# A change to a kernel

A Trainium2 kernel in raw Bass. Each change is traced through the code before it is run; then its result is given, and at the end why.

## The inputs

From the reference program:

~~~python
D_MODEL = 1024
BATCH = 1
SEQ = 1024
DEPTH = 1
HEAD_DIM = 64
GDN_HEADS = 6
GDN_DIM = GDN_HEADS * HEAD_DIM
GDN_CONV = 4
GDN_CHUNK = 64
NSA_HEADS = 6
NSA_KV_HEADS = 2
NSA_GROUP = NSA_HEADS // NSA_KV_HEADS
NSA_DIM = NSA_HEADS * HEAD_DIM
NSA_KV_DIM = NSA_KV_HEADS * HEAD_DIM
CMP_STRIDE = 16
CMP_LEN = 2 * CMP_STRIDE
SEL_BLOCK = 64
SEL_TOPK = 8
WINDOW = 512
Q_BLOCK = 128
CONV_CH = 256
CONV_WIDTH = 31
MIX_DIM = GDN_DIM + NSA_DIM + CONV_CH
D_FF = 2816
FFN_CONV = 3
ROPE_THETA = 10000.0
EPS = 1e-6
NEG = -1e30
FORCE = 1e4
SPLIT_SIZES = (GDN_DIM, GDN_DIM, GDN_DIM, GDN_DIM, GDN_HEADS, GDN_HEADS,
               NSA_DIM, NSA_KV_DIM, NSA_KV_DIM, NSA_KV_DIM, NSA_KV_DIM, NSA_KV_DIM, NSA_KV_DIM,
               3 * NSA_HEADS, 2 * CONV_CH)
IN_DIM = sum(SPLIT_SIZES)
kernel_name = "hybrid_gdn_nsa_conformer_block"
_drawn_inputs = setup_inputs
def setup_inputs(seed: int = 0) -> dict:
    key = jax.random.key(seed)
    ks = jax.random.split(key, 26)
    f32 = jnp.float32
    nrm = lambda k, shape, sc: jax.random.normal(k, shape, f32) * sc
    gain = lambda k, n: 1.0 + 0.05 * jax.random.normal(k, (DEPTH, n), f32)
    dt = jnp.exp(jax.random.uniform(ks[10], (DEPTH, GDN_HEADS), f32, math.log(1e-3), math.log(1e-1)))
    return {
        "x": jax.random.normal(ks[0], (BATCH, SEQ, D_MODEL), f32),
        "positions": (jnp.arange(SEQ, dtype=jnp.int32)[None, :]
                      + jax.random.randint(ks[1], (BATCH, 1), 0, SEQ, dtype=jnp.int32)),
        "norm_mix_pre": gain(ks[2], D_MODEL),
        "norm_mix_post": gain(ks[3], D_MODEL),
        "norm_ffn_pre": gain(ks[4], D_MODEL),
        "norm_ffn_post": gain(ks[5], D_MODEL),
        "w_in": nrm(ks[6], (DEPTH, D_MODEL, IN_DIM), D_MODEL ** -0.5),
        "w_out": nrm(ks[7], (DEPTH, MIX_DIM, D_MODEL), MIX_DIM ** -0.5),
        "gdn_conv_w": nrm(ks[8], (DEPTH, GDN_CONV, 3 * GDN_DIM), GDN_CONV ** -0.5),
        "gdn_a_log": jnp.log(jax.random.uniform(ks[9], (DEPTH, GDN_HEADS), f32, 1.0, 16.0)),
        "gdn_dt_bias": dt + jnp.log(-jnp.expm1(-dt)),
        "gdn_norm_g": gain(ks[11], HEAD_DIM),
        "nsa_cmp_wk": nrm(ks[12], (DEPTH, CMP_LEN, HEAD_DIM, HEAD_DIM), (CMP_LEN * HEAD_DIM) ** -0.5),
        "nsa_cmp_wv": nrm(ks[13], (DEPTH, CMP_LEN, HEAD_DIM, HEAD_DIM), (CMP_LEN * HEAD_DIM) ** -0.5),
        "nsa_cmp_pe_k": nrm(ks[14], (DEPTH, CMP_LEN, HEAD_DIM), 0.02),
        "nsa_cmp_pe_v": nrm(ks[15], (DEPTH, CMP_LEN, HEAD_DIM), 0.02),
        "cc_dw_w": nrm(ks[16], (DEPTH, CONV_WIDTH, CONV_CH), CONV_WIDTH ** -0.5),
        "cc_dw_b": nrm(ks[17], (DEPTH, CONV_CH), 0.02),
        "cc_ln_g": gain(ks[18], CONV_CH),
        "cc_ln_b": nrm(ks[19], (DEPTH, CONV_CH), 0.02),
        "ffn_w_up": nrm(ks[20], (DEPTH, D_MODEL, 2 * D_FF), D_MODEL ** -0.5),
        "ffn_conv_w": nrm(ks[21], (DEPTH, FFN_CONV, 2 * D_FF), FFN_CONV ** -0.5),
        "ffn_w_down": nrm(ks[22], (DEPTH, D_FF, D_MODEL), D_FF ** -0.5),
    }
def setup_inputs(seed=0):
    import zlib
    import numpy as np
    out = dict(_drawn_inputs(seed))
    spreads = {}
    factors = {'nsa_cmp_pe_k': 22.322, 'nsa_cmp_pe_v': 4.584, 'cc_dw_b': 3.027, 'cc_ln_b': 5.28}
    for name, (base, spread) in spreads.items():
        noise = np.random.default_rng([zlib.crc32(name.encode()), seed]).standard_normal(out[name].shape)
        drawn = base * np.exp(spread * noise) if base else spread * noise
        out[name] = __import__('jax').numpy.asarray(drawn.astype(out[name].dtype))
    for name, factor in factors.items():
        out[name] = (out[name] * factor).astype(out[name].dtype)
    return out
~~~

## The kernel

This version passes the check below. Parts that the changes do not touch are left out, as marked.

~~~python
import math
from contextlib import ExitStack
import numpy as np
import concourse.bass as bass
from concourse import mybir
F32 = mybir.dt.float32
BF16 = mybir.dt.bfloat16
I32 = mybir.dt.int32
F32R = mybir.dt.float32r
ACT = mybir.ActivationFunctionType
ALU = mybir.AluOpType
AX = mybir.AxisListType
P = 128
S = 1024
D = 1024
NT = S // P
# ... lines 17 to 21 left out
NH = 6
KV = 2
GRP = NH // KV
# ... lines 25 to 27 left out
SLC = 64
NSLC = S // SLC
TOPK = 8
WINDOW = 512
# ... lines 32 to 34 left out
NF = DFF // P
EPS = 1e-6
FORCE = 1e4
NEG = -1e30
# ... lines 39 to 62 left out
    def view(self, at, shape, dtype=F32):
        words = int(np.prod(shape)) // (2 if dtype == BF16 else 1)
        v = self.arena[:, at:at + words]
        if dtype != F32:
            v = v.bitcast(dtype)
        if len(shape) > 1:
            names = " ".join(f"d{i}" for i in range(len(shape)))
            v = v.rearrange(f"p ({names}) -> p {names}", **{f"d{i}": n for i, n in enumerate(shape)})
        return v
def bc(ap, dim, n):
    v = ap.unsqueeze(dim)
    shape = list(v.shape)
    shape[dim] = n
    return v.broadcast_to(shape)
class Count:
    def __init__(self, sem):
        self.sem, self.n = sem, 0
    def up(self, ins):
        ins.then_inc(self.sem, 1)
        self.n += 1
        return ins
    def settle(self, eng):
        eng.wait_ge(self.sem, self.n)
SPLIT_W = 1.0 / 64
def inv_freq():
    return (1.0 / (np.float32(THETA) ** (np.arange(0, HD, 2, dtype=np.float32) / np.float32(HD)))).astype(np.float32)
PC_GMIX, PC_GFFN, PC_GCONV, PC_CCW, PC_CCB, PC_LNG, PC_LNB, PC_GNG = 0, 8, 16, 52, 114, 116, 118, 120
# ... lines 90 to 120 left out
    for t, kind, kv in GROUPS:
# ... lines 122 to 133 left out
    at, places, after = 0, [], []
# ... lines 135 to 161 left out
ORDER = (
# ... lines 163 to 173 left out
MIX = [next(_next[name]) for name in ORDER]
# ... lines 175 to 194 left out
UP_ORDER = (
# ... lines 196 to 214 left out
    "h4.16 t0.15 l1.17 s3.16 k6.16 c0.15 l4.16 h3.16 v1.15 l3.16 d18 a2.16 k7.16 s5.17 a5.16 h5.17 v0.15 h2.17 l5.17 k1.17 s6.17 y15 "
    "l2.17 s7.17 h6.17 t1.16 l6.17 p15 h7.17 h1.18 a3.16 l7.17 x15 h4.17 c1.16 t0.16 l1.18 s3.17 k6.17 l4.17 c0.16 h3.17 v1.16 l3.17 "
    "d19 a2.17 k7.17 s5.18 a5.17 h5.18 v0.16 h2.18 l5.18 k1.18 s6.18 y16 l2.18 s7.18 h6.18 t1.17 l6.18 p16 h7.18 h1.19 a3.17 l7.18 "
    "x16 h4.18 c1.17 t0.17 l1.19 s3.18 k6.18 l4.18 c0.17 h3.18 v1.17 l3.18 d20 a2.18 k7.18 s5.19 a5.18 h5.19 v0.17 h2.19 l5.19 k1.19 "
    "s6.19 y17 l2.19 s7.19 h6.19 t1.18 l6.19 a3.18 p17 h7.19 h1.20 l7.19 h4.19 c1.18 x17 t0.18 l1.20 s3.19 k6.19 l4.19 c0.18 h3.19 "
    "v1.18 l3.19 d21 a2.19 k7.19 s5.20 a5.19 h5.20 v0.18 h2.20 l5.20 k1.20 s6.20 y18 l2.20 s7.20 h6.20 t1.19 l6.20 a3.19 p18 h7.20 "
    "h1.21 l7.20 h4.20 c1.19 x18 t0.19 l1.21 s3.20 k6.20 l4.20 c0.19 h3.20 v1.19 l3.20 k7.20 a2.20 e0 a5.20 s5.21 h2.21 e2 v0.19 "
    "h5.21 l2.21 k1.21 s6.21 y19 l5.21 s7.21 h6.21 t1.20 l6.21 a3.20 p19 h7.21 h4.21 l7.21 c1.20 t0.20 x19 l4.21 s3.21 k6.21 c0.20 "
    "h3.21 i0 l3.21 e1 a2.21 f0 v0.20 i1 g0 k7.21 v1.20 y20 a5.21 i2 p20 f1 t1.21 g1 j0 j1 x20 f2 a3.21 c1.21 t0.21 g2 v1.21 c0.21 "
    "v0.21 y21 p21 "
)
# ... lines 226 to 231 stand in the diff
    "kc_hi": ("rope_arg", 2),
    "kc_lo": ("pool_own", 4),
    "qk_in1": ("w_gate", 128),
    "wo_mm": ("cm_done", 18),
    "v_tp": ("h_tp", 8),
# ... lines 237 to 306 left out
def build(nc, a, out, scratch, qkv_mid, act_mid, tri_mid, inv_mid, invt_mid):
    ctx = ExitStack()
    with ctx:
        sem_names = {}
        def sem(name):
            if name not in sem_names:
                sem_names[name] = ctx.enter_context(nc.semaphore(name))
            return sem_names[name]
        def late(name, value=0):
            early, base = LATE[name]
            return sem(early), base + value
        arena_at = -(-nc.sbuf_base // 32) * 32
        arena = ctx.enter_context(nc.sbuf_tensor("arena", [P, 53200], F32))
        R = Regions(arena)
# ... lines 321 to 323 left out
        def rounded(name, at, shape):
            return shaped(nc.alloc_sbuf_tensor_at(name, [P, math.prod(shape)], F32R, offset=arena_at + 4 * at), shape)
        def plain(name, at, shape):
            return shaped(nc.alloc_sbuf_tensor_at(name, [P, math.prod(shape)], F32, offset=arena_at + 4 * at), shape)
        psum = ctx.enter_context(nc.psum_tensor("psum", [P, 8, 512], F32))
# ... lines 329 to 362 left out
        kT = rounded("kT", 32864, [2 * KV, S])
# ... lines 364 to 374 left out
        def small(shape, dtype=F32):
            words = int(np.prod(shape))
            if dtype == BF16:
                words = (words + 1) // 2
            v = R.view(at[0], shape, dtype)
            at[0] += words
            assert at[0] <= 53200
            return v
# ... lines 383 to 391 left out
        ident = small([P])
# ... lines 393 to 407 left out
        pos_f = small([NT + 1])
        lnst = small([NT, 6])
        lnag = small([NT, 2])
        lnr = small([NT])
        ones_c = small([1])
        gng = small([1])
# ... lines 414 to 421 stand in the diff
        scored = small([4, NSLC])
        small([-at[0] % 8])
        kcs = rounded("kcs", at[0], [KV, CH])
        small([KV, CH])
        ss, rs = small([12]), small([12])
        ss2, rs2 = small([GH]), small([GH])
        cmx, csum = small([NH]), small([NH])
        nmx, psums, coef = small([2]), small([2 * NH]), small([NH])
# ... lines 430 to 436 stand in the diff
        def mix1(shape, dtype=F32):
            w = int(np.prod(shape)) // (2 if dtype == BF16 else 1)
            v_ = R.view(m1[0], shape, dtype)
            m1[0] += w
            return v_
        m2 = [42336]
        def mix2(shape, dtype=F32):
            w = int(np.prod(shape)) // (2 if dtype == BF16 else 1)
            v_ = R.view(m2[0], shape, dtype)
            m2[0] += w
            return v_
        Umask = mix1([CH])
        SL = mix1([P])
# ... lines 450 to 456 stand in the diff
        m1[0] = 8192
        ctok = R.view(46176, [NT, CCH])
        mix = plain("mix", 0, [KD, S])
        cact = mix[:, 6:8]
        mix_q = rounded("mix_q", 0, [KD, S])
        mixp_at = (40960, 29696, 30720, 31744)
        mix_p = [rounded(f"mix_p{c}", w, [KD, P]) for c, w in enumerate(mixp_at)]
        mixp_of = lambda t: (0, 1, 2, 3, 1, 2, 3, 1)[t]
        qn, kn, MIc, kg0, qg, vt0 = [mix1([GH, HD]) for _ in range(6)]
        kTn = mix1([3, P])
        LTc1 = mix1([GH, CH])
# ... lines 468 to 505 left out
        qstk = [mix2r(f"qstk{kv}", [GRP, P]) for kv in range(KV)]
# ... lines 507 to 605 left out
        def conf_normal(v):
            v.wait_ge(sem("cc_rs"), 1)
# ... lines 608 to 617 left out
        def conf_spread(act):
            act.wait_ge(sem("cc_ag"), NT)
            act.activation(lnr, lnag[:, :, 1], ACT.Ln, bias=eps_c).then_inc(sem("cc_rt"), 1)
            act.wait_ge(sem("cc_rt"), 1)
            act.activation(lnr, lnr, ACT.Exp, scale=-0.5).then_inc(sem("cc_rs"), 1)
        def conf_act(act):
            act.wait_ge(sem("cc_bk"), 1)
            act.wait_ge(sem("cm_done"), NU_CM)
            for c in range(2):
                act.activation(cact[:, c], x_ps[c], ACT.Silu, scale=pcol[:, PC_LNG + c:PC_LNG + c + 1],
# ... lines 628 to 634 stand in the diff
            if step in nsa_p3:
                return 3, sem("n_p3m"), sem("n_p3"), nsa_p3.index(step)
            return 6, sem("n_ptm"), sem("n_pt"), pt_use(step)
        def nt_turned(eng, step):
            _, turned, _, u = nt_at(step)
            eng.wait_ge(turned, u + 1)
        def probs(u):
            t, kind, _ = GROUPS[u // GRP]
            k0, k1 = key_blocks(t, kind)
            return R.view(p_area + p_at[u], [(k1 - k0) * P])
        def s_use(t, kind, h):
            return 2 * NH * t + NH * (1 - kind) + h
        s_banks = []
        for t, kind, _ in GROUPS:
            k0, k1 = key_blocks(t, kind)
# ... lines 650 to 652 left out
        def s_psum(u, n):
            return psum[:, s_banks[u][0]:s_banks[u][-1] + 1, :].rearrange("p a b -> p (a b)")[:, 0:n]
# ... lines 655 to 713 left out
        def mixer_constants(pool, own, part):
            def fill(m, value):
                own.up(pool.memset(m, value))
            def keep(m, pattern, base, cm, fill_, op=ALU.is_ge):
                own.settle(pool)
                own.up(pool.affine_select(out=m, in_=m, compare_op=op, fill=fill_, base=base, pattern=pattern, channel_multiplier=cm))
            if part == 0:
                fill(ones_c, 1.0)
                fill(tri, 1.0)
                keep(tri, [[1, NSLC], [-1, NSLC]], 0, 0, 0.0, ALU.is_gt)
                for m in (maskD, Ucum, SL, XTc[:, 0]):
                    fill(m, 0.0)
# ... lines 726 to 747 stand in the diff
                        cur = 2 * (4 + i) + half
                        for c0, c1, value in ((0, 1, FORCE), (cur - 1, cur + 1, FORCE), (cur + 1, NSLC, -1.0)):
# ... lines 750 to 759 stand in the diff
                rows = LO if part == 1 else HI
                keep(maskD[rows], [[1, CH]], 0, -1, NEG)
                keep(Umask[rows], [[1, CH]], 0, -1, 0.0)
                fill(Ucum[rows, rows], 1.0)
                fill(SL[rows, rows], 1.0)
                keep(Ucum[rows, rows], [[1, CH]], 0, -1, 0.0)
                keep(SL[rows, rows], [[-1, CH]], 0, 1, 0.0, ALU.is_gt)
                fill(half_ones[rows.start // CH][rows], 1.0)
# ... lines 768 to 780 left out
        def mixer_pool(pool, inv):
# ... lines 782 to 799 left out
            def B1(t, c):
# ... lines 801 to 804 left out
                pool.tensor_tensor(Sbd, Sbd, bc(EGL[:, t, c], 2, P), ALU.mult).then_inc(sem("b_dec"), 1)
            def A3a(t):
                if t:
                    pool.wait_ge(sem("g_D"), t)
                pool.tensor_tensor(Drhs, bc(Umask, 1, GH), bc(graw[:, GH * t:GH * t + GH], 2, CH), ALU.mult).then_inc(sem("g_drhs"), 1)
                pool.wait_ge(sem("g_DT"), t + 1)
                pool.tensor_tensor(DTb, DTc, bc(beta[:, GH * t:GH * t + GH], 2, CH), ALU.mult).then_inc(sem("g_DTb"), 1)
# ... lines 812 to 833 left out
            def Nc1(t):
                if t == 0:
                    pool.wait_ge(sem("n_pcn"), 1)
                    pool.affine_select(out=csc, in_=csc, compare_op=ALU.is_ge, fill=0.0, base=-(CLEN - 1),
                                       pattern=[[0, NH], [-STRIDE, CH]], channel_multiplier=1).then_inc(sem("n_pc0"), 1)
            def add(t, n):
                if n == 0:
                    pool.wait_ge(sem("n_ot"), t + 1)
                else:
                    pool.wait_ge(sem("n_pt"), pt_use(("Nb", t, 0)) + 1)
                pool.tensor_tensor(oacc, oacc, otmp, ALU.add).then_inc(sem("n_acc"), 1)
            def Nc3(t):
                add(t, 0)
            def Nb(t, kind):
# ... lines 848 to 871 left out
        def mixer_act(act):
# ... lines 873 to 885 left out
            def I3():
                act.wait_ge(sem("kcT_mm"), 1)
                act.activation(kcs.rearrange("p k c -> p (k c)"), psum[:, 2, 256:256 + KV * CH], ACT.Copy).then_inc(sem("kcT_out"), 1)
            def I4():
                act.wait_ge(sem("vc_mm"), 1)
                act.wait_ge(sem("kc_zero"), 2)
                for kv, rows in enumerate(ck_rows):
                    vc = psum[rows, 3, HD:2 * HD]
                    for p in range(kv, kv + 2):
                        act.activation(vcbd[rows, p, HD * kv:HD * kv + HD], vc, ACT.Copy).then_inc(sem("vc_out"), 1)
                    act.activation(cv[rows], vc, ACT.Copy).then_inc(sem("vc_out"), 1)
# ... lines 897 to 902 left out
            def A1s(t):
                act.wait_ge(sem("g_ss"), t + 1)
                act.activation(rs, ss, ACT.Ln, bias=eps_c).then_inc(sem("g_ln"), 1)
                act.wait_ge(sem("g_ln"), t + 1)
                act.activation(rs, rs, ACT.Exp, scale=-0.5).then_inc(sem("g_rs"), 1)
            def A1b(t):
                act.wait_ge(sem("g_v"), t + 1)
                act.activation(flat(vt[t % 2]), psum[:, 0, 0:GDIM], ACT.Copy).then_inc(sem("g_vt"), 1)
            def A2a(t):
                act.wait_ge(sem("g_t1"), t + 1)
                act.activation(kTn, psum[:, 1, 0:GDIM].rearrange("p (h c) -> p h c", h=3), ACT.Copy).then_inc(sem("g_kT"), 1)
            def A2b(t):
                act.wait_ge(sem("g_t2"), 2 * t + 2)
                act.activation(flat(qT), psum[:, 1, 0:GDIM], ACT.Copy).then_inc(sem("g_qT"), 1)
# ... lines 917 to 919 left out
            def A4(t):
                act.wait_ge(sem("g_uwm"), 2 * t + 1)
                act.activation(flat(uu[t % 2]), psum[:, 0, 0:GDIM], ACT.Copy).then_inc(sem("g_uw"), 1)
                act.wait_ge(sem("g_uwm"), 2 * t + 2)
                act.activation(nwq[t % 2][:, :, 0:4:3], psum[:, 1, 0:GDIM].rearrange("p (h c d) -> p h c d", h=3, c=2), ACT.Copy, scale=-1.0).then_inc(sem("g_uw"), 1)
            def C1(t, c):
# ... lines 926 to 930 left out
                act.activation(flat(on)[rows], psum[rows, 2, 0:GDIM], ACT.Copy).then_inc(sem("c_oc"), 1)
                act.activation(flat(sq2)[rows], psum[rows, 2, 0:GDIM], ACT.Square).then_inc(sem("c_sq"), 1)
            def C1s(t):
                act.wait_ge(sem("c_ss"), t + 1)
                act.activation(rs2, ss2, ACT.Ln, bias=eps_c, scale=1.0 / HD).then_inc(sem("c_ln"), 1)
                act.wait_ge(sem("c_ln"), t + 1)
                act.activation(rs2, rs2, ACT.Exp, scale=-0.5).then_inc(sem("c_rs"), 1)
            def Nq(t, kv):
                act.wait_ge(sem("n_ptm"), pt_use(("Nq", t, kv)) + 1)
                act.activation(qstk[kv].rearrange("p g c -> p (g c)"), psum[:, 6, 0:GDIM], ACT.Copy).then_inc(sem("n_pt"), 1)
            def Nc1(t):
                act.wait_ge(sem("n_csc"), t + 1)
                act.activation(flat(csc), flat(csc), ACT.Exp).then_inc(sem("n_cex"), 1)
            def Nc2(t):
                u = pt_use(("Nc2", t))
# ... lines 946 to 953 stand in the diff
                n = (k1 - k0) * P
                act.wait_ge(sem("n_mx"), u + 1)
                if p_after[u] is not None:
# ... lines 957 to 963 stand in the diff
                bank, _, done, _ = nt_at(("NT",) + of)
                act.activation(pt[x % 2].rearrange("p g c -> p (g c)"), psum[:, bank, 0:GDIM], ACT.Copy).then_inc(done, 1)
            def Nu(t, kind, kv):
                rows = (LO, HI)[kv]
                act.wait_ge(sem("n_om"), GROUPS.index((t, kind, kv)) + 1)
                for tok in (LO, HI):
                    act.activation(ot[rows, :, tok], psum[tok, 7, 0:GDIM // 2].rearrange("p (g c) -> p g c", g=GRP), ACT.Copy)\
                        .then_inc(late("n_ou")[0], 1)
            def No(t):
                act.wait_ge(sem("n_ptm"), pt_use(("No", t)) + 1)
                tok = slice(t * P, (t + 1) * P)
                act.activation(mix[:, 3:6, tok], psum[:, 6, 0:GDIM].rearrange("p (h c) -> p h c", h=3), ACT.Copy).then_inc(sem("n_pt"), 1)
            def WO(c):
# ... lines 977 to 979 left out
                if c == 2:
                    act.wait_ge(sem("n_sm"), 2 * NH * NT)
# ... lines 982 to 988 left out
                act.activation(wo_p[c], WO_IN[c], ACT.Copy, scale=1.0 - SPLIT_W).then_inc(late("wo_hi")[0], 1)
            def WM(t):
                if t:
                    act.wait_ge(sem("c_m"), 2 * NT)
                else:
                    act.wait_ge(sem("n_ptm"), pt_use(("Nq", NT - 1, 1)) + 1)
                mix_split_hi(act, t)
            run(dict(I0=I0, I2=I2, I3=I3, I4=I4, WO=WO, WM=WM, A1a=A1a, A1s=A1s, A1b=A1b, A2a=A2a, A2b=A2b, A3a=A3a, A4=A4, C1=C1, C1s=C1s, Nq=Nq, Nc1=Nc1, Nc2=Nc2,
                     Nidx=Nidx, Nx=Nx, NT=NT_, Nu=Nu, No=No))
        def mixer_dve(v):
# ... lines 999 to 1005 left out
            def I1():
                v.wait_ge(sem("kc_mm"), 1)
                v.wait_ge(sem("kc_zero"), 2)
                for tab, dst in ((cos_t, ck_cos), (sin_t, ck_sin)):
                    for rows in ck_rows:
                        v.tensor_tensor(dst[rows].rearrange("p (c d) -> p c d", d=32), psum[rows, 3, 0:HD].rearrange("p (c d) -> p c d", d=32),
                                        bc(tab[rows, NT], 1, 2), ALU.mult).then_inc(sem("kc_mul"), 1)
# ... lines 1013 to 1016 left out
            def A1r(t):
                v.wait_ge(sem("g_sq"), 2 * t + 2)
                v.tensor_reduce(ss, sq, AX.X, ALU.add).then_inc(sem("g_ss"), 1)
            def A1n(t):
# ... lines 1021 to 1023 left out
                v.scalar_tensor_tensor(out=qn, in0=psum[:, 0, 0:GDIM].rearrange("p (h d) -> p h d", h=GH), scalar=HD ** -0.5,
                                       in1=bc(rs[:, 0:GH], 2, HD), op0=ALU.mult, op1=ALU.mult).then_inc(sem("g_n"), 1)
# ... lines 1026 to 1043 left out
            def X(t):
# ... lines 1045 to 1065 left out
            def C1r(t):
                v.wait_ge(sem("c_sq"), 2 * t + 2)
                v.tensor_reduce(ss2, sq2, AX.X, ALU.add).then_inc(sem("c_ss"), 1)
            def C1n(t):
# ... lines 1070 to 1073 left out
                v.tensor_tensor(on, on, bc(rs2, 2, HD), ALU.mult).then_inc(sem("c_on"), 1)
            def C2(t):
# ... lines 1076 to 1084 left out
            def Nc1(t):
# ... lines 1086 to 1088 left out
                if t:
                    v.wait_ge(sem("n_ptm"), pt_use(("Nc2", t - 1)) + 1)
                else:
                    v.wait_ge(sem("cc_act"), 2)
                v.tensor_tensor(csc, ps, bc(cmx, 2, CH), ALU.subtract).then_inc(sem("n_csc"), 1)
            def Nc1b(t):
# ... lines 1095 to 1097 left out
                v.tensor_tensor(csc, csc, bc(csum, 2, CH), ALU.mult).then_inc(sem("n_pcn"), 1)
            def Nc3(t):
# ... lines 1100 to 1102 left out
                v.tensor_tensor(otmp, heads(psum[:, 7, 0:GDIM]), bc(gates[:, t, :, 0], 2, HD), ALU.mult).then_inc(sem("n_ot"), 1)
            def Nr(t, kv, part):
                i4 = t - 4
                of_i, of_j = bc(imp, 1, NSLC), bc(imp, 2, NSLC)
                if part == 0:
# ... lines 1108 to 1110 left out
                    then(v.tensor_reduce(pg[:, 1:1 + CH], pcs, AX.X, ALU.add))
                    then(v.tensor_reduce(imp, pg[:, 1:1 + CH].rearrange("p (j i) -> p j i", i=4), AX.X, ALU.add))
# ... lines 1113 to 1115 left out
                    then(v.tensor_tensor(imp, imp, forced[:, i4], ALU.add))
                elif part == 2:
                    then(v.tensor_tensor(cmpe, of_i, of_j, ALU.is_equal))
                    then(v.tensor_tensor(cmpe, cmpe, tri, ALU.mult))
                    then(v.tensor_tensor(cmpg, of_i, of_j, ALU.is_gt))
                else:
# ... lines 1122 to 1136 stand in the diff
                then(v.tensor_tensor(coef, coef, gates[:, t, :, 1 + kind], ALU.mult))
                v.wait_ge(sem("n_ptm"), pt_use(("Nb", t, kind)) + 1)
                if kind and t:
                    v.wait_ge(sem("n_ptm"), pt_use(("No", t - 1)) + 1)
                elif kind == 0:
                    v.wait_ge(sem("n_acc"), 2 * t + 1)
                grouped = lambda ap: ap.rearrange("p (k g) d -> p k g d", k=KV)
                v.tensor_tensor(grouped(oacc if kind else otmp), psum[:, 6, 0:GDIM].rearrange("p (g k d) -> p k g d", g=GRP, k=KV),
                                grouped(bc(coef, 2, HD)), ALU.mult).then_inc(sem("n_pt"), 1)
# ... lines 1146 to 1153 left out
        def mixer_pe(pe):
# ... lines 1155 to 1172 left out
            def I2():
                pe.wait_ge(*late("kc_lo", 1))
                pe.wait_ge(sem("gp_exp"), 6)
                pe.transpose(psum[:, 2, 256:256 + KV * CH], kctf, ident).then_inc(sem("kcT_mm"), 1)
# ... lines 1177 to 1223 left out
            def per_chunk(out, lhs, rhs, start=True):
                for h in range(GH):
                    for rows in (LO, HI):
                        ins = pe.matmul(out[rows, h * CH:(h + 1) * CH], lhs[rows, h], rhs[rows, h], start=start, stop=True,
                                        skip_group_check=True)
                return ins
            def A3a(t):
# ... lines 1231 to 1234 left out
                pe.matmul(o, SL, Drhs, start=False, stop=True, skip_group_check=True).then_inc(sem("g_D"), 1)
# ... lines 1236 to 1252 left out
            def X(t):
# ... lines 1254 to 1291 left out
            def B3(t, c):
# ... lines 1293 to 1295 left out
                for h in range(GH):
                    ins = pe.matmul(psum[O_AT[c], 2, h * CH:(h + 1) * CH], QTc[t % 2][rows, h], vn[rows, h], start=False, stop=True,
                                    skip_group_check=True)
                ins.then_inc(sem("b_o"), 1)
            def C2(t):
# ... lines 1301 to 1303 left out
            def pt_free(step):
                u = pt_use(step)
                if u:
                    pe.wait_ge(sem("n_pt"), u)
            def Nq(t, kv):
# ... lines 1309 to 1314 left out
                ins.then_inc(sem("n_ptm"), 1)
            def Nc1(t):
                pe.wait_ge(sem("n_pt"), pt_use(("Nq", t, 1)) + 1)
                if t:
                    pe.wait_ge(sem("n_exp"), 2 * NH * t)
# ... lines 1320 to 1326 left out
            def Nc2(t):
                pt_free(("Nc2", t))
                pe.wait_ge(sem("n_pc0"), 1) if t == 0 else pe.wait_ge(sem("n_pcn"), t + 1)
                for p in range(3):
                    ins = pe.transpose(psum[:, 6, p * P:(p + 1) * P], csc.rearrange("p h c -> p (h c)")[:, p * P:(p + 1) * P], ident)
                ins.then_inc(sem("n_ptm"), 1)
            def Nc3(t):
                u = pt_use(("Nc2", t))
                pe.wait_ge(sem("n_pt"), u + 1)
                if t == 0:
                    pe.wait_ge(sem("vcbd_in"), 32)
                pe.wait_ge(*late("n_ou", 2 * (4 * t + 2)))
# ... lines 1339 to 1350 stand in the diff
                kv, g = divmod(h, GRP)
                if u % (2 * NH) == 0:
# ... lines 1353 to 1376 stand in the diff
                bank, turned, done, n = nt_at(step)
                if step == nsa_p3[0]:
                    pe.wait_ge(sem("kc_mul"), 4)
                    pe.wait_ge(sem("vc_out"), 6)
                if n:
                    pe.wait_ge(done, n)
                u = s_use(t, kind, GRP * kv)
                pe.wait_ge(sem("n_exp"), u + GRP)
                k0, _ = key_blocks(t, kind)
                for g in range(GRP):
                    ins = pe.transpose(psum[:, bank, g * P:(g + 1) * P], probs(u + g)[:, (b - k0) * P:(b - k0 + 1) * P], ident)
                ins.then_inc(turned, 1)
            def NV(t, kind, kv, b):
# ... lines 1390 to 1393 left out
                k0, k1 = key_blocks(t, kind)
# ... lines 1395 to 1404 left out
            def Nb(t, kind):
                pt_free(("Nb", t, kind))
                pe.wait_ge(*late("n_ou", 2 * (GROUPS.index((t, kind, 1)) + 1)))
                for g in range(GRP):
                    ins = pe.transpose(psum[:, 6, g * P:(g + 1) * P], ot[:, g], ident)
                ins.then_inc(sem("n_ptm"), 1)
            def No(t):
                pt_free(("No", t))
                pe.wait_ge(sem("n_acc"), 2 * t + 2)
                for p in range(3):
                    ins = pe.transpose(psum[:, 6, p * P:(p + 1) * P], flat(oacc)[:, p * P:(p + 1) * P], ident)
                ins.then_inc(sem("n_ptm"), 1)
            def WP(t, k):
                if t == k == 0:
# ... lines 1419 to 1425 stand in the diff
            act.wait_ge(sem("cc_act"), 2)
            if t >= 4:
                act.wait_ge(*late("wo_mm", max(x for x in range(t) if mixp_of(x) == mixp_of(t)) + 1))
            act.activation(mix_p[mixp_of(t)], mix[:, :, t * P:(t + 1) * P], ACT.Copy, scale=SPLIT_W).then_inc(sem("mx_hi"), 1)
        def mix_split_lo(v, t):
            v.wait_ge(sem("mx_hi"), t + 1)
# ... lines 1432 to 1434 left out
        def wout_product(pe, t, ks, first, last):
# ... lines 1436 to 1455 left out
        def wout_loads(sp):
            sp.wait_ge(sem("g_v"), NT)
            sp.wait_ge(sem("n_ptm"), pt_use(("Nq", NT - 1, 1)) + 1)
# ... lines 1459 to 1462 left out
            sp.wait_ge(sem("n_sm"), 2 * NH * NT)
# ... lines 1464 to 1474 left out
            sp.wait_ge(sem("n_ptm"), pt_use(("No", NT - 1)) + 1)
# ... lines 1476 to 1488 left out
        def wout_act(act):
            def W1(t):
                act.wait_ge(*late("wo_mm", t + 1))
                act.activation(mix_p[mixp_of(t)].rearrange("p k c -> p (k c)"), wm_ps[WM_SLOT[t]], ACT.Square,
                               accum_out=wss[:, t:t + 1]).then_inc(late("w_sq")[0], 1)
                act.wait_ge(*late("w_sq", t + 1))
                act.activation(wrs[:, t:t + 1], wss[:, t:t + 1], ACT.Ln, bias=eps_w, scale=1.0 / D).then_inc(late("w_ln")[0], 1)
                act.wait_ge(*late("w_ln", t + 1))
                act.activation(wrs[:, t:t + 1], wrs[:, t:t + 1], ACT.Exp, scale=-0.5).then_inc(late("w_rs")[0], 1)
            def WN(t):
                act.wait_ge(*late("x1", t + 1))
                act.activation(hn2[t % 3], x1[t % 2], ACT.Square, accum_out=wss[:, NT + t:NT + t + 1]).then_inc(late("v_sq")[0], 1)
                act.wait_ge(*late("v_sq", t + 1))
                act.activation(wrs[:, NT + t:NT + t + 1], wss[:, NT + t:NT + t + 1], ACT.Ln, bias=eps_c, scale=1.0 / D).then_inc(late("v_ln")[0], 1)
                act.wait_ge(*late("v_ln", t + 1))
                act.activation(wrs[:, NT + t:NT + t + 1], wrs[:, NT + t:NT + t + 1], ACT.Exp, scale=-0.5).then_inc(late("v_rs")[0], 1)
# ... lines 1505 to 1604 left out
        def last_mult(eng, *forms):
            eng.wait_ge(*late("up_mm", 2 * CLASSIC + max(n for n, m in enumerate(MULTS) if m[0] in forms) + 1))
# ... lines 1607 to 1663 left out
        def up_split_hi(act, u):
# ... lines 1665 to 1667 left out
            act.activation(up_p[up_slot(u)], up_st[up_slot(u)], ACT.Copy, scale=1.0 - SPLIT_W).then_inc(late("up_hi")[0], 1)
# ... lines 1669 to 1675 left out
        def split_mult_hi(act, i, j):
# ... lines 1677 to 1690 left out
            act.activation(slab_p[n % RING], part_source(i, j), ACT.Copy, scale=1.0 - SPLIT_W).then_inc(late("up_hi")[0], 1)
# ... lines 1692 to 1702 left out
        def up_act(act):
            for s in range(2):
                act.wait_ge(sem(f"x1_st{s}"), 16 * NT // 2)
            def tapped(g, j):
                act.activation(y_of(g, j), conv_source(g, j), ACT.Copy, scale=tap(2, 2 * j + g)).then_inc(late("up_tap")[0], 1)
# ... lines 1708 to 1724 left out
            def t_hi(i):
# ... lines 1726 to 1734 left out
                act.activation(t_p[i], t_f[i], ACT.Copy, scale=SPLIT_W).then_inc(late("t_hi")[0], 1)
# ... lines 1736 to 1738 left out
            def copied(i, j):
# ... lines 1740 to 1743 left out
                act.activation(u_s[i], mult_ps(i, j), ACT.Copy).then_inc(late("c_cp")[0], 1)
# ... lines 1745 to 1860 left out
        def dn_split_hi(act, kk):
# ... lines 1862 to 1866 left out
            act.activation(dn_p[kk % 4], dn_st[kk % 4], ACT.Copy, scale=1.0 - SPLIT_W).then_inc(late("dn_hi")[0], 1)
# ... lines 1868 to 1890 left out
        def act_split_hi(act, kk):
# ... lines 1892 to 1903 left out
            act.activation(ap_p[kk % 4], act_rows(kk), ACT.Copy, scale=SPLIT_W).then_inc(late("ap_hi")[0], 1)
# ... lines 1905 to 1947 left out
        def down_act(act):
            act.preload_act_table_set("natural_log_exp_and_others")
            def norm(t):
                act.wait_ge(*late("dn_t", t + 1))
                if t == NT - 1:
# ... lines 1953 to 1959 left out
                    act.activation(wrs[:, t:t + 1], wss[:, t + 1:t + 2], ACT.Ln, bias=half_ss, scale=1.0 / D).then_inc(late("f_ln")[0], 1)
                else:
                    act.activation(junk2, dn_ps[t % HT], ACT.Square, accum_out=wss[:, t:t + 1]).then_inc(late("f_sq")[0], 1)
                    act.wait_ge(*late("f_sq", t + 1))
                    act.activation(wrs[:, t:t + 1], wss[:, t:t + 1], ACT.Ln, bias=eps_w, scale=1.0 / D).then_inc(late("f_ln")[0], 1)
                act.wait_ge(*late("f_ln", t + 1))
                act.activation(wrs[:, t:t + 1], wrs[:, t:t + 1], ACT.Exp, scale=-0.5).then_inc(late("f_rs")[0], 1)
# ... lines 1967 to 2020 left out
        def down_pe(pe):
# ... lines 2022 to 2034 left out
            for m in range(2):
                k0 = NF * m
# ... lines 2037 to 2057 left out
                for t in tiles:
                    last = t == NT - 1
# ... lines 2060 to 2066 left out
        def piece_load(sp, n):
# ... lines 2068 to 2082 left out
            if kind == "q":
# ... lines 2084 to 2086 left out
                sp.dma_start(st[:, :, NH * HD:NH * HD + 2 * GH], rows[:, :, C_GA:C_GA + 2 * GH]).then_inc(sem("w_gate"), 16)
                sp.dma_start(st[:, :, NH * HD + 2 * GH:], rows[:, :, C_NG:C_NG + 3 * NH]).then_inc(sem("w_gate"), 16)
# ... lines 2089 to 2098 left out
        def split_hi(act, n):
# ... lines 2100 to 2116 left out
            act.activation(p, st, ACT.Copy, scale=1.0 - SPLIT_W).then_inc(sem("w_hi"), 1)
# ... lines 2118 to 2149 left out
        def q_hi(act, t):
            act.wait_ge(sem("rot"), 2 * NT + 2 * t + 2)
            act.activation(qs[t][:, :, 0], qtmp[t % 2], ACT.Copy, scale=1.0 - SPLIT_W).then_inc(sem("q_hi"), 1)
# ... lines 2153 to 2276 left out
        def _(act):
# ... lines 2278 to 2280 left out
            def square(t):
                act.wait_ge(sem(f"x_in{t % 4}"), 16 * (t // 4 + 1))
                act.activation(xsq, x_in[t % 4], ACT.Square, accum_out=ssq[:, t:t + 1]).then_inc(sem("ssq"), 1)
                act.wait_ge(sem("ssq"), 2 * t + 1)
                act.activation(rms[:, t:t + 1], ssq[:, t:t + 1], ACT.Ln, bias=eps_c, scale=1.0 / D).then_inc(sem("ssq"), 1)
                act.wait_ge(sem("ssq"), 2 * t + 2)
                act.activation(rstd[:, t:t + 1], rms[:, t:t + 1], ACT.Exp, scale=-0.5).then_inc(sem("rms"), 1)
# ... lines 2288 to 2300 left out
            for i in range(U_KC):
# ... lines 2302 to 2308 left out
                if i < U_CONV:
                    if i % 2 == 0:
                        act.activation(cacc[:, i // 2], ps, ACT.Copy, scale=1.0 / SPLIT_W).then_inc(sem("cu_out"), 1)
                    else:
                        act.activation(glu[i // 2], ps, ACT.Tanh, scale=0.5 / SPLIT_W).then_inc(sem("cu_out"), 1)
                elif i < U_Z:
# ... lines 2315 to 2318 left out
                    act.activation(y_qkv[c % 3], ps, ACT.Copy,
                                   scale=pcol[:, PC_GCONV + 27 + c:PC_GCONV + 28 + c]).then_inc(sem("tap0"), 1)
                else:
                    act.activation(zT[:, i - U_Z], ps, ACT.Silu, scale=1.0 / SPLIT_W).then_inc(sem("z_out"), 1)
# ... lines 2323 to 2328 left out
            for t in range(NT):
                act.wait_ge(sem("tm_done"), t + 1)
                act.activation(val[:, t], tm_bank("KV", t).rearrange("p (w c) -> p w c", w=4)[:, 1:4:2, :], ACT.Copy,
                               scale=1.0 / SPLIT_W).then_inc(sem("tm_act"), 1)
# ... lines 2333 to 2338 left out
            for t in range(NT):
                act.wait_ge(sem("tm_done"), NT + t + 1)
                ps = tm_bank("Q", t)
                act.activation(ab[:, t], ps[:, NH * HD:NH * HD + 2 * GH], ACT.Copy, scale=1.0 / SPLIT_W).then_inc(sem("ab_out"), 1)
                act.activation(gate[:, t], ps[:, NH * HD + 2 * GH:QCOLS], ACT.Copy, scale=1.0 / SPLIT_W).then_inc(sem("tm_act"), 1)
# ... lines 2344 to 2355 left out
            act.activation(stat_a, stat_b, ACT.Exp, scale=-1.0).then_inc(sem("gp_e"), 1)
            act.wait_ge(sem("gp_e"), 1)
            act.activation(stat_a, stat_a, ACT.Ln, bias=ones_c).then_inc(sem("gp_e"), 1)
            act.activation(alog, alog, ACT.Exp).then_inc(sem("gp_e"), 1)
            act.activation(stat_c, ab[:, :, GH:], ACT.Exp, scale=-1.0).then_inc(sem("gp_e"), 1)
# ... lines 2361 to 2371 left out
        def _(v):
            own = Count(sem("dve_own"))
            c1 = 6.28125
# ... lines 2375 to 2623 left out
~~~

## The check

Each version is built for the chip and then run in the instruction-level simulator with its race detector on. The run must end, and the outputs must be finite and agree with the reference within bounds. A version can fail by a data race, a semaphore race, a deadlock, NaN or inf, wrong values, a read of memory that it has not written, or a refusal by the build. The simulator fills memory that was never written with NaN and refuses most reads of bytes that still belong to an earlier tile. The race detector takes semaphore waits and drains, with what follows from them, as order. Queue order serves between TensorE's matmuls and transposes, except in the row-tile case below; on another engine it does not order a compute instruction's write after an earlier compute instruction's read, whatever the distance. It also counts as data races, when nothing orders them, two engines on one PSUM bank and 32-partition quadrant, reads included; two matmuls from different row tiles of one tiling mode into one bank and quadrant; and two Pool instructions in which different Q7 cores both read or both write the same 16 partitions, the cores being counted from each operand's start partition. A wait on an engine's compute instruction covers its earlier compute instructions. Most reads of SBUF or PSUM bytes last written under another tensor's name are refused, padding included.

## Change 1, to the kernel above

~~~diff
--- before.py
+++ after.py
@@ -226,6 +226,7 @@
 UP_STEPS = [(x[0],) + tuple(int(y) if y.isdigit() else y for y in x[1:].split(".")) for x in UP_ORDER.split()]
 LATE = {
     "n_cv": ("prow_zeroed", 1),
+    "n_seen": ("cc_rs", 1),
     "n_ou": ("pos_zeroed", 1),
     "qkv_st": ("prow_in", 224),
     "qk_in0": ("pos_in", 64),
@@ -414,8 +415,8 @@
         dtb = small([GH])
         alog = small([GH])
         maskD = small([CH], BF16)
-        ident_r, causal_r, far_r = [rounded(name, 39008 + P * n, [P]) for n, name in enumerate(("ident_r", "causal_r", "far_r"))]
-        causal, far = [R.view(39008 + P * n, [P]) for n in (3, 4)]
+        win = R.view(39008, [5 * P], BF16)
+        far, causal = win[:, 0:P], win[:, 4 * P:]
         stat_c = small([NT, GH])
         tri = small([NSLC, NSLC], BF16)
         forced = small([4, NSLC])
@@ -430,7 +431,6 @@
         pg = small([CH + 1])
         imp, rank = small([NSLC]), small([NSLC])
         selb = small([KV, NSLC])
-        selT = small([KV, P], BF16)
         wck = R.view(48224, [CLEN, HD])
         wcv = R.view(0, [CLEN, HD])
         m1 = [44128]
@@ -450,7 +450,7 @@
         mix1([CH])
         Ucum = mix1([P])
         half_ones = [mix1([P]) for _ in range(2)]
-        blk_of = mix1([S], BF16)
+        seen = mix1([KV, S], BF16)
         cmask = mix1([NT, CH], BF16)
         nm = mix1([LEVELS, CH])
         assert m1[0] <= 46176
@@ -628,7 +628,7 @@
                                bias=pcol[:, PC_LNB + c:PC_LNB + c + 1]).then_inc(sem("cc_act"), 1)
         nsa_nt = [s for s in MIX if s[0] == "NT"]
         nsa_p3 = nsa_nt[5::2]
-        nsa_pt = [s for s in MIX if s[0] in ("Nq", "Nc2", "Nidx", "Nb", "No") or s in nsa_nt and s not in nsa_p3]
+        nsa_pt = [s for s in MIX if s[0] in ("Nq", "Nc2", "Nb", "No") or s in nsa_nt and s not in nsa_p3]
         def pt_use(step):
             return nsa_pt.index(step)
         def nt_at(step):
@@ -726,22 +726,21 @@
                 fill(blk_neg, -1.0)
                 for m in (Umask,):
                     fill(m, 1.0)
-                for m in (causal, far):
-                    fill(m, 0.0)
                 fill(cmask, 0.0)
-                fill(blk_of, 1.0)
-                fill(selT, 0.0)
                 fill(nm, -1.0)
                 fill(half_ones[0], 0.0)
                 fill(half_ones[1], 0.0)
                 fill(forced, 0.0)
                 fill(scored, 1.0)
             elif part == CONST_PARTS - 1:
-                keep(causal, [[-1, P]], 0, 1, NEG)
+                own.settle(pool)
+                fill(win, 0.0)
+                for kv in range(KV):
+                    fill(seen[:, kv, S - P:], 0.0)
                 keep(far, [[1, P]], 0, -1, NEG, ALU.is_gt)
+                for m in (causal, seen[:, 0, S - P:], seen[:, 1, S - P:]):
+                    keep(m, [[-1, P]], 0, 1, NEG)
                 keep(cmask, [[P, NT], [-STRIDE, CH]], -(CLEN - 1), 1, NEG)
-                keep(blk_of, [[1, S]], 0, -SLC, 0.0)
-                keep(blk_of, [[-1, S]], SLC - 1, SLC, 0.0)
                 own.settle(pool)
                 for i in range(4):
                     for half, rows in enumerate((LO, HI)):
@@ -750,10 +749,6 @@
                             if c0 < c1:
                                 fill(forced[rows, i, c0:c1], value)
                                 fill(scored[rows, i, c0:c1], 0.0)
-                own.settle(pool)
-                own.up(pool.tensor_tensor(ident_r, ident, ident, ALU.mult))
-                for made, m in ((causal_r, causal), (far_r, far)):
-                    own.up(pool.tensor_tensor(made, m, m, ALU.add))
                 own.settle(pool)
                 pool.memset(rank, 0.0).then_inc(sem("mix_consts"), 1)
             elif part in (1, 3):
@@ -946,8 +941,11 @@
                 act.wait_ge(sem("n_ptm"), u + 1)
                 act.activation(ptc.rearrange("p h c -> p (h c)"), psum[:, 6, 0:GDIM], ACT.Copy).then_inc(sem("n_pt"), 1)
             def Nidx(t):
-                act.wait_ge(sem("n_ptm"), pt_use(("Nidx", t)) + 1)
-                act.activation(selT[0:NSLC], psum[0:NSLC, 6, 0:2 * P].rearrange("p (k c) -> p k c", k=KV), ACT.Copy).then_inc(sem("n_pt"), 1)
+                act.wait_ge(sem("n_sel"), 2 * (t - 3))
+                if t > 4:
+                    act.wait_ge(sem("n_mx"), s_use(t - 1, 0, NH - 1) + 1)
+                act.activation(seen[:, :, S - P - t * P:S - P].rearrange("p k (j c) -> p k j c", c=SLC),
+                               bc(selb[:, :, 0:2 * t], 3, SLC), ACT.Copy).then_inc(late("n_seen")[0], 1)
             def Nx(t, kind, h):
                 k0, k1 = key_blocks(t, kind)
                 u = s_use(t, kind, h)
@@ -957,7 +955,7 @@
                     t_, kind_, kv_ = GROUPS[p_after[u] // GRP]
                     nt_turned(act, ("NT", t_, kind_, kv_, key_blocks(t_, kind_)[1] - 1))
                 act.activation(probs(u), s_psum(u, n), ACT.Exp,
-                               bias=nmx[:, u % 2:u % 2 + 1], accum_out=psums[:, NH * kind + h:NH * kind + h + 1]).then_inc(sem("n_exp"), 1)
+                               scale=-1.0, bias=nmx[:, u % 2:u % 2 + 1], accum_out=psums[:, NH * kind + h:NH * kind + h + 1]).then_inc(sem("n_exp"), 1)
             def NT_(*of):
                 x = nsa_nt.index(("NT",) + of)
                 nt_turned(act, ("NT",) + of)
@@ -1122,15 +1120,20 @@
                     then(v.tensor_tensor(cmpg, cmpg, cmpe, ALU.add))
                     then(v.tensor_reduce(rank, cmpg, AX.X, ALU.add))
                     if kv == 0 and i4:
-                        v.wait_ge(sem("n_ptm"), pt_use(("Nidx", t - 1)) + 1)
+                        v.wait_ge(*late("n_seen", t - 4))
                     v.tensor_scalar(selb[:, kv], rank, float(TOPK), NEG, ALU.is_ge, ALU.mult).then_inc(sem("n_sel"), 1)
             def Ns(t, kind, h):
                 k0, k1 = key_blocks(t, kind)
                 u = s_use(t, kind, h)
                 n = (k1 - k0) * P
                 v.wait_ge(sem("n_sm"), u + 1)
-                v.tensor_reduce(nmx[:, u % 2:u % 2 + 1], s_psum(u, n), AX.X, ALU.max,
-                                negate=True).then_inc(sem("n_mx"), 1)
+                hidden = win[:, 5 * P - n:]
+                if kind == 0 and t >= 4:
+                    hidden = seen[:, h // GRP, S - n:]
+                    if h == 0:
+                        v.wait_ge(*late("n_seen", t - 3))
+                v.tensor_tensor_reduce(out=s_psum(u, n), in0=s_psum(u, n), in1=hidden, scale=-1.0, scalar=-NEG, op0=ALU.add, op1=ALU.min,
+                                       accum_out=nmx[:, u % 2:u % 2 + 1]).then_inc(sem("n_mx"), 1)
             def Nb(t, kind):
                 v.wait_ge(sem("n_exp"), s_use(t, kind, NH - 1) + 1)
                 then(v.reciprocal(coef, psums[:, NH * kind:NH * kind + NH]))
@@ -1339,12 +1342,6 @@
                 for p in range(3):
                     ins = pe.matmul(psum[:, 7, p * P:(p + 1) * P], ptc[:, p], vcbd[:, p], start=True, stop=True)
                 ins.then_inc(late("n_cv")[0], 1)
-            def Nidx(t):
-                pt_free(("Nidx", t))
-                pe.wait_ge(sem("n_sel"), 2 * (t - 3))
-                for kv in range(KV):
-                    ins = pe.transpose(psum[0:NSLC, 6, kv * P:(kv + 1) * P], selb[:, kv], ident)
-                ins.then_inc(sem("n_ptm"), 1)
             def Ns(t, kind, h):
                 k0, k1 = key_blocks(t, kind)
                 u = s_use(t, kind, h)
@@ -1353,24 +1350,11 @@
                     pe.wait_ge(sem("n_csc"), t + 1)
                 elif s_before(u) is not None:
                     pe.wait_ge(sem("n_exp"), s_before(u) + 1)
-                if kind == 0 and h == 0 and t >= 4:
-                    pe.wait_ge(sem("n_pt"), pt_use(("Nidx", t)) + 1)
                 for c0 in range(k0, k1, 4):
                     c1 = min(c0 + 4, k1)
                     bank = s_banks[u][(c0 - k0) // 4]
                     o = psum[:, bank, 0:(c1 - c0) * P]
-                    last = c1 == k1
-                    sel = kind == 0 and t >= 4
-                    far_c = kind == 1 and t >= WINDOW // P and c0 == k0
-                    cs = min(c1, t)
-                    masked = sel and cs > c0
-                    if masked:
-                        pe.matmul(o[:, 0:(cs - c0) * P], selT[:, kv], blk_of[:, c0 * P:cs * P], start=True, stop=True, skip_group_check=True)
-                    ins = pe.matmul(o, qstk[kv][:, g], kT[:, KV * kind + kv, c0 * P:c1 * P], start=not masked, stop=True, skip_group_check=True)
-                    if far_c:
-                        ins = pe.matmul(o[:, 0:P], ident_r, far_r, start=False, stop=True, skip_group_check=True)
-                    if last:
-                        ins = pe.matmul(o[:, (c1 - c0 - 1) * P:], ident_r, causal_r, start=False, stop=True, skip_group_check=True)
+                    ins = pe.matmul(o, qstk[kv][:, g], kT[:, KV * kind + kv, c0 * P:c1 * P], start=True, stop=True, skip_group_check=True)
                 ins.then_inc(sem("n_sm"), 1)
             def NT_(t, kind, kv, b):
                 step = ("NT", t, kind, kv, b)
@@ -1419,7 +1403,7 @@
                     pe.wait_ge(sem("g_uw"), 2 * NT)
                 wout_product(pe, t, [k], k == 0, False)
             run(dict(WP=WP, I0=I0, I1=I1, IV=IV, I2=I2, A1a=A1a, A1b=A1b, A2a=A2a, A2b=A2b, A3a=A3a, A3b=A3b, M=M, X=X, XT=XT, A4=A4, B1=B1, B2=B2, B3=B3,
-                     C2=C2, Nq=Nq, Nc1=Nc1, Nc2=Nc2, Nc3=Nc3, Nidx=Nidx, Ns=Ns, NT=NT_, NV=NV, Nb=Nb, No=No))
+                     C2=C2, Nq=Nq, Nc1=Nc1, Nc2=Nc2, Nc3=Nc3, Ns=Ns, NT=NT_, NV=NV, Nb=Nb, No=No))
         def mix_split_hi(act, t):
             act.wait_ge(sem("c_m"), 2 * t + 2)
             act.wait_ge(sem("n_pt"), pt_use(("No", t)) + 1)
~~~

### Trace

**Step 1, the hunks in order.**
- `LATE` gains `"n_seen": ("cc_rs", 1)`.
- `ident_r`, `causal_r`, `far_r`, `causal`, `far` (640 words at 39008) become `win`, 5*128 bf16 = 320 words at 39008. `far` is its first 128 columns and `causal` its last 128.
- `selT`, the last `small`, goes.
- `blk_of` (512 words) becomes `seen` [2, 1024] bf16 (1024 words). `cmask` and `nm` move up by 512 words.
- `Nidx` leaves `nsa_pt`.
- Pool constants: the fills of `win` and of the last 128 columns of `seen` move to the last part. The `blk_of` selects and the rounded copies go.
- ACT `Nidx` now writes `seen` from `selb` and increments `n_seen`.
- ACT `Nx` gets `scale=-1.0`.
- DVE `Nr` waits on `n_seen`. DVE `Ns` becomes an in-place `tensor_tensor_reduce` on PSUM.
- PE `Nidx` goes. PE `Ns` keeps one matmul per bank.

**Step 2, space.** Does `assert m1[0] <= 46176` still hold? From 44128: `Umask` to 44192, `SL` to 44320, the spare to 44384, `Ucum` to 44512, `half_ones` to 44768, `seen` to 45792, `cmask` (8*64/2 = 256) to 46048, then `nm` = 64*LEVELS with CH = 64. LEVELS is on a line left out. LEVELS = 2 ends exactly at 46176, which passes; LEVELS of 3 or more trips the assert. The old code allowed up to 10. `tri_mid`, `inv_mid` and `invt_mid` point to a block inversion with few merge levels, but no printed line fixes the number. It stays open as a build risk.

**Step 3, small areas.** `selT` was the last `small`, so `kcs` and its alignment do not move. `win` lies inside the former 39008..39648. Its first write is in the last constant part, where `ident_r` was also first written. No foreign wait stood between the start of that part and the old `ident_r` write, only `own.settle`, so whatever freed those words precedes the part.

**Step 4, Pool order.** `fill(win, 0.0)` and the two `seen` fills come first, and each `keep` begins with `own.settle(pool)`. The select on `far` therefore follows its fill, as do those on `causal` and both `seen` tails. A settle precedes the `rank` memset that raises `mix_consts`. Every operand starts at partition 0, so each core keeps its own partitions.

**Step 5, mask contents.** `far` keeps 0 where c-p > 0; `causal` keeps 0 where p-c >= 0.
- t=0: n=128, `win[:, 512:]` is causal alone.
- t=3: n=512, three zero blocks then causal.
- t=4, kind 1: the window keys span 5 blocks, n=640, giving far, three zero blocks, causal.

These match the removed `far_c` and `last` matmuls.

**Step 6, selected keys.** For t=4, kind 0: n=640 and `seen[:, kv, 384:]` is read. `Nidx(4)` writes columns 384..896, 8 blocks of 64, from `selb[:, :, 0:8]`; 896..1024 is the Pool's causal tail. For t=7, columns 0..896 come from 14 blocks and the read starts at 0. Every column read has a writer. The old code masked only keys below t*128, the same extent. `h // GRP` gives the kv that `divmod` gives the PE. The ACT operands are [128, 2, 2t, 64], three free dims on both sides.

**Step 7, arithmetic.** Is the sign right? The out value is -(s+m). The running minimum from `-NEG` = 1e30 is -max(s+m), the value the old negated max gave. `Nx` computes exp(-(-(s+m)) - max). A hidden key gives exp of about -1e30, which is 0. The diagonal key is always visible, so the minimum is a visible key's negated score. Only one mask is added to any column. This takes scale to act before the reduction, which the argument names suggest.

**Step 8, operand legality.** There is one tensor input from PSUM (fp32) and one from SBUF (bf16). The Trainium skill's PSUM page allows at most one PSUM tensor input for VectorE and asks for 4-byte writes there. The out is fp32 over the same elements as in0. Both inputs start at partition 0. The accumulator lands in fp32 `nmx`.

**Step 9, PSUM hand-off.** PE raises `n_sm`, DVE waits `u + 1` and writes, ACT waits `n_mx` at `u + 1`, and PE reuses the bank after `n_exp` or, at a tile's first use, behind `Nc1`'s wait on `n_exp` 12t. The DVE write sits in the window of the old DVE read. `nmx[:, u % 2]` keeps its reuse rule.

**Step 10, `seen` reads and rewrites.** RAW: DVE `Ns(4,0,0)` waits `late("n_seen", 1)`, i.e. `cc_rs` >= 2, the value after `Nidx(4)`; for t=7 it waits 5, after four increments. WAR: `Nidx(5)` waits `n_mx` >= s_use(4,0,5)+1 = 48+6+5+1 = 60, which covers all tile-4 readers. `selb` WAR: `Nr(5,0,3)` waits `cc_rs` >= 2, so `Nidx(4)` has read it; kv=1 follows on the same queue.

**Step 11, semaphore sharing.** Could an `n_seen` increment meet the `cc_rs` >= 1 wait in `conf_normal`? `conf_spread` makes the one base increment on ACT. `Nidx(4)` waits for `n_sel` from DVE, and `conf_normal` leads to `cc_act`, for which DVE `Nc1(0)` waits. The wait has passed long before the next increment.

**Step 12, deadlock.** PE `Nidx(t)` used to follow PE `Ns(t-1,0,5)`, or the old `selT` overwrite would have raced. So in MIX order ACT reaches `Nidx(t)` after the exps that `Ns(t-1,0,5)` needs. `n_mx` 12t can then arrive. DVE `Ns(t,0,0)` comes after the `Nr` that feeds `Nidx(t)`. No cycle shows. `run` is left out, but PE, ACT and DVE dicts already lack some steps, so a PE-less `Nidx` is in its style.

**Step 13, removed waits and renumbering.** The PE loses its `n_sel` wait, its pt wait and the wait for `Nidx`; its matmul no longer reads `selT`. `qstk` is covered by `Nc1`'s wait on `n_pt`. All `pt_use` values are recomputed without `Nidx`, and neither engine increments `n_pt` or `n_ptm` for it.

**Step 14, first mask read.** Does DVE see the Pool's `win`? The old PE read `causal_r` at t=0, so PE was ordered after `mix_consts`; the `n_sm` wait carries that to DVE. No printed hunk removes such a wait.

**Step 15, later owners.** `wout_loads` and `WO(2)` wait `n_sm` >= 96. Formerly that ended every read of the mask constants; now DVE `Ns(7,0,5)` reads `seen` after `n_sm` 96. If a destination behind that wait covered the part of 44768..45792 that `Ns(7,0,5)` reads, it would race. The destinations are left out; `kT` at 32864, still read only by PE, is a natural one. No printed address overlaps.

**Step 16, weighing.** No printed line gives a certain fault. Ranked by when they would be met: the assert of step 2 at build, then reuse behind `n_sm` in step 15. The riskiest new access is ACT's rewrite of `seen` while DVE reads it, closed by `act.wait_ge(sem("n_mx"), s_use(t - 1, 0, NH - 1) + 1)`. The forecast is that the version passes.

Verdict before the run: it passes the check (chance of passing: 71 in 100).

### Result

The version passed the check.

## Why change 1 passed

A near version produced NaN or inf:

~~~text
NonfiniteError: dt.float32@psum_set+2048:[[4096, 128], [1, 128]]_acted has 8128 nonfinite elements, 49.609375%
~~~

From that version to this one (the hunks that bear on the fault; 12 others are left out):

~~~diff
--- before.py
+++ after.py
@@ -958,5 +956,5 @@
                     nt_turned(act, ("NT", t_, kind_, kv_, key_blocks(t_, kind_)[1] - 1))
                 act.activation(probs(u), s_psum(u, n), ACT.Exp,
-                               bias=nmx[:, u % 2:u % 2 + 1], accum_out=psums[:, NH * kind + h:NH * kind + h + 1]).then_inc(sem("n_exp"), 1)
+                               scale=-1.0, bias=nmx[:, u % 2:u % 2 + 1], accum_out=psums[:, NH * kind + h:NH * kind + h + 1]).then_inc(sem("n_exp"), 1)
             def NT_(*of):
                 x = nsa_nt.index(("NT",) + of)
@@ -1130,5 +1128,11 @@
                 n = (k1 - k0) * P
                 v.wait_ge(sem("n_sm"), u + 1)
-                v.tensor_tensor_reduce(out=s_psum(u, n), in0=s_psum(u, n), in1=R.view(0, [n]), scale=-1.0, scalar=3.0e38, op0=ALU.add, op1=ALU.min, accum_out=nmx[:, u % 2:u % 2 + 1]).then_inc(sem("n_mx"), 1)
+                hidden = win[:, 5 * P - n:]
+                if kind == 0 and t >= 4:
+                    hidden = seen[:, h // GRP, S - n:]
+                    if h == 0:
+                        v.wait_ge(*late("n_seen", t - 3))
+                v.tensor_tensor_reduce(out=s_psum(u, n), in0=s_psum(u, n), in1=hidden, scale=-1.0, scalar=-NEG, op0=ALU.add, op1=ALU.min,
+                                       accum_out=nmx[:, u % 2:u % 2 + 1]).then_inc(sem("n_mx"), 1)
             def Nb(t, kind):
                 v.wait_ge(sem("n_exp"), s_use(t, kind, NH - 1) + 1)
@@ -1353,22 +1351,9 @@
                 elif s_before(u) is not None:
                     pe.wait_ge(sem("n_exp"), s_before(u) + 1)
-                if kind == 0 and h == 0 and t >= 4:
-                    pe.wait_ge(sem("n_pt"), pt_use(("Nidx", t)) + 1)
                 for c0 in range(k0, k1, 4):
                     c1 = min(c0 + 4, k1)
                     bank = s_banks[u][(c0 - k0) // 4]
                     o = psum[:, bank, 0:(c1 - c0) * P]
-                    last = c1 == k1
-                    sel = kind == 0 and t >= 4
-                    far_c = kind == 1 and t >= WINDOW // P and c0 == k0
-                    cs = min(c1, t)
-                    masked = sel and cs > c0
-                    if masked:
-                        pe.matmul(o[:, 0:(cs - c0) * P], selT[:, kv], blk_of[:, c0 * P:cs * P], start=True, stop=True, skip_group_check=True)
-                    ins = pe.matmul(o, qstk[kv][:, g], kT[:, KV * kind + kv, c0 * P:c1 * P], start=not masked, stop=True, skip_group_check=True)
-                    if far_c:
-                        ins = pe.matmul(o[:, 0:P], ident_r, far_r, start=False, stop=True, skip_group_check=True)
-                    if last:
-                        ins = pe.matmul(o[:, (c1 - c0 - 1) * P:], ident_r, causal_r, start=False, stop=True, skip_group_check=True)
+                    ins = pe.matmul(o, qstk[kv][:, g], kT[:, KV * kind + kv, c0 * P:c1 * P], start=True, stop=True, skip_group_check=True)
                 ins.then_inc(sem("n_sm"), 1)
             def NT_(t, kind, kv, b):
~~~

The easiest place to break is the sign. `v.tensor_tensor_reduce(out=s_psum(u, n), ..., scale=-1.0, ..., op1=ALU.min` now leaves negated scores in PSUM, so `Nx` must negate them again: `scale=-1.0, bias=nmx[:, u % 2:u % 2 + 1]`. Then exp receives (s+m) - max, and a hidden key gives exp of about -1e30, which is 0.

The near version had the negating reduce but no `scale=-1.0` in `Nx`. Its PE still added the causal mask by `causal_r`. A hidden score of about -2e30 became about +2e30 in PSUM, and exp of that is inf. The message counts 8128 nonfinite elements in a 128 by 128 activation: 128*127/2 = 8128, or 49.609375% of 16384. That is exactly the keys above the causal diagonal, so the likely access is an `Nx` on a one-block tile such as t=0. Its `in1=R.view(0, [n])` added unrelated words as well, but such words would not give an exact triangle.

In the passing version the mask comes from `hidden`, added once before the negation, and the diagonal key keeps the minimum at a visible key's negated score. The rule rests on the code's arithmetic and the message's count.

On a chip. No chip run of this version is shown, and a pass in the simulator leaves that open.

The trace in hindsight. The forecast was right. Step 7 decided it: it follows the sign through the minimum and through `Nx`, the very place where the near version failed. Steps 5 and 6 give the mask columns correctly. One sentence of step 4 is false as written: the same part also fills `forced[rows, ...]` and `scored[rows, ...]` with `rows` at `HI`, which do not start at partition 0. The operands of `win` and `seen` do, and the `own.settle(pool)` calls before and after those fills keep them apart from the full-height instructions. Step 2 rested on the unseen LEVELS; its sum is right, and the build settles that LEVELS is at most 2. Step 5 took the five-block window from an unseen `key_blocks`. Steps 12 and 14 inferred the MIX order and the wait on `mix_consts`, and step 15 left the later owners open; the pass settles these for the simulator only. One gap: `cmask` and `nm` now lie 512 words higher and are filled in part 0, and the earlier owner of the newly used words was not examined.

To carry over. When a reduction is changed to write its operand back negated, check that each later reader applies the opposite sign, and follow a masked element of about -1e30 through to the exponential.
